# A change to a kernel

A Trainium2 kernel in Tile. Each change is traced through the code before it is run; then its result is given, and at the end why.

## The inputs

From the reference program:

~~~python
D_MODEL = 1024
BATCH = 1
SEQ = 256
DEPTH = 1
HEAD_DIM = 64
NSA_HEADS = D_MODEL // (2 * HEAD_DIM)
NSA_KV_GROUPS = max(1, NSA_HEADS // 4)
NSA_HPG = NSA_HEADS // NSA_KV_GROUPS
NSA_CMP_LEN = 32
NSA_CMP_STRIDE = 16
NSA_CMP_HID = 128
NSA_SEL_BLOCK = 64
NSA_SEL_TOP = 16
NSA_WINDOW = 512
NSA_Q_CHUNK = 64
MOBA_HEADS = D_MODEL // (2 * HEAD_DIM)
MOBA_BLOCK = 256
MOBA_TOP = 3
MOBA_Q_CHUNK = 32
N_EXPERTS = 32
TOP_K = 4
D_FF = 1024
SWIGLU_LIMIT = 7.0
SWIGLU_ALPHA = 1.702
MOE_BLOCK = 128
EPS = 1e-6
NEG = -1e30
FORCE_SCORE = 1e4
NSA_W = NSA_HEADS * HEAD_DIM
NSA_KV_W = NSA_KV_GROUPS * HEAD_DIM
MOBA_W = MOBA_HEADS * HEAD_DIM
MIX_W = NSA_W + MOBA_W
IN_WIDTHS = (NSA_W, NSA_KV_W, NSA_KV_W, NSA_KV_W, NSA_KV_W, NSA_KV_W, NSA_KV_W,
             3 * NSA_HEADS, MOBA_W, MOBA_W, MOBA_W)
IN_W = sum(IN_WIDTHS)
_gather_blocks = jax.vmap(jax.vmap(lambda blocks, idx: blocks[idx]))
DEPTH_2 = 2
N_META = 16
N_MIXERS = 2
SB_HEADS = 16
Q_BLOCK = 128
LRU_BLOCKS = 8
def setup_inputs(seed=0):
    out = dict(first_inputs(seed))
    for name, value in second_inputs(seed + 1).items():
        if name != "x":
            out[name + "_2"] = value
    return out
def setup_inputs(seed=0):
    import zlib
    import numpy as np
    out = dict(_drawn_inputs(seed))
    spreads = {}
    factors = {'ada_b': 2.932,
     'ln1_g': 8.0,
     'ln2_g': 4.435,
     'nsa_q_gain': 8.0,
     'nsa_k_gain': 8.0,
     'nsa_cmp_pos': 3.545,
     'moba_q_gain': 8.0,
     'moba_k_gain': 8.0,
     'router_b': 3.46,
     'exp_b1': 8.0,
     'exp_b2': 42.502,
     'norm_mix_2': 3.074,
     'lru_conv_b_2': 49.584,
     'lru_b_rg_2': 200.0,
     'lru_b_ig_2': 163.539,
     'norm_final_2': 23.533,
     'norm_mlp_2': 6.531}
    for name, (base, spread) in spreads.items():
        noise = np.random.default_rng([zlib.crc32(name.encode()), seed]).standard_normal(out[name].shape)
        drawn = base * np.exp(spread * noise) if base else spread * noise
        out[name] = jnp.asarray(drawn.astype(out[name].dtype))
    for name, factor in factors.items():
        out[name] = (out[name] * factor).astype(out[name].dtype)
    return out
~~~

## The kernel

This version passes the check below. Parts that the changes do not touch are left out, as marked.

~~~python
from contextlib import ExitStack
import numpy as np
import concourse.bass as bass
from concourse import mybir
F32 = mybir.dt.float32
F32R = mybir.dt.float32r
BF16 = mybir.dt.bfloat16
I32 = mybir.dt.int32
U32 = mybir.dt.uint32
AF = mybir.ActivationFunctionType
ALU = mybir.AluOpType
AX = mybir.AxisListType
ET = mybir.EngineType
PSUM = bass.MemoryType.PSUM
NEG = -1.0e30
EPS = 1e-6
S = 256
META = 16
NT = META + S
N_EXP = 32
N_WIDE = 2
N_FIRST = 2
LNEXP = "natural_log_exp_and_others"
def _consts():
    k = np.arange(128)
    a = np.arange(32)
    keep, once = {}, {}
    keep["ident"] = np.eye(128)
    keep["mean"] = np.full((128, 128), 1.0 / 1024)
    sel = np.zeros((128, 48))
# ... lines 31 to 69 left out
    once["keyrow"] = np.tile(ko, (128, 1))
# ... lines 71 to 73 left out
    once["caprow"] = np.tile(np.where(a < N_EXP - N_WIDE, 64.0, 128.0), (128, 1))
# ... lines 75 to 101 left out
    return off, np.ascontiguousarray(np.concatenate(cols, axis=1)), np.ascontiguousarray(x0)
class Stream:
    def __init__(self, nc, raw, spl, depth, ahead, cut):
        self.nc, self.raw, self.spl = nc, raw, spl
        self.items, self.units, self.raws = [], [], []
        self.left, self.tiles, self.done = [], {}, {}
        self.base = self.n_load = self.n_split = self.n_get = self.n_raw = 0
        self.ahead, self.cut = ahead, cut
        self.limit = self.hold = None
        self.bufs = [(lambda: raw.tile([128, 2048], F32, name="wraw", tag="wraw"), None, -1)] * depth
    def widen(self, places, until):
        self.bufs = [(p, until, -1) for p in places] + self.bufs
# ... lines 114 to 138 left out
    def split_to(self, n):
        nc = self.nc
        while self.n_split < min(n, len(self.units) if self.hold is None else self.hold):
            u = self.n_split
            i, view = self.units[u]
            if i >= self.n_load:
                break
            src = view(self.tiles[i])
            w = self.spl.tile([128, 2, 1024], F32R, name="wsp", tag="wsp")
            hi, lo = w[:, 0], w[:, 1]
            sh = src.shape
            hv, lv, lr = hi, lo, hi.bitcast(F32)
            if len(sh) == 3:
                hv, lv, lr = (x.rearrange("p (a b) -> p a b", a=sh[1]) for x in (hv, lv, lr))
            elif len(sh) == 4:
                hv, lv, lr = (x.rearrange("p (a b c) -> p a b c", a=sh[1], b=sh[2]) for x in (hv, lv, lr))
            nc.scalar.copy(out=hv, in_=src)
            e = nc.gpsimd if self.cut[u % len(self.cut)] == "P" else nc.vector
            e.tensor_tensor(out=lv, in0=src, in1=lr, op=ALU.subtract)
            self.done[u] = (hi, lo)
            self.n_split += 1
            self.left[i] -= 1
            if self.left[i] == 0:
                del self.tiles[i]
                self.pump()
# ... lines 164 to 168 left out
    def get_raw(self):
        i = self.raws[self.n_raw]
        self.n_raw += 1
        def used():
            self.left[i] = 0
            del self.tiles[i]
            self.pump()
        return self.tiles[i], used
# ... lines 177 to 190 left out
class Ker:
    def __init__(self, ctx, tc, A, coff, tap=None):
        self.ctx, self.tc, self.nc, self.A = ctx, tc, tc.nc, A
# ... lines 194 to 196 left out
    def pool(self, name, bufs=1, space=None, ctx=None):
# ... lines 198 to 211 left out
    def later(self, f, now=False):
        self.soon.append(f)
        if now:
            self.flush()
    def flush(self, keep=0):
        while len(self.soon) > keep:
            self.soon.pop(0)()
# ... lines 219 to 221 left out
    def mm3(self, o, wh, wl, xh, xl, first, last):
        mm = self.nc.tensor.matmul
        mm(o, lhsT=wh, rhs=xh, start=first, stop=False)
        mm(o, lhsT=wh, rhs=xl, start=False, stop=False)
        mm(o, lhsT=wl, rhs=xh, start=False, stop=last)
    def rsqrt(self, out, ms, tmp, tmp2, e=None):
        nc = self.nc
        p = out.shape[0]
        v = e or nc.vector
        nc.scalar.activation(out=out, in_=ms, func=AF.Ln, bias=self.eps[:p])
        nc.vector.tensor_scalar(out=tmp2, in0=ms, scalar1=EPS, scalar2=None, op0=ALU.add)
        nc.scalar.activation(out=out, in_=out, func=AF.Exp, scale=-0.5)
        v.tensor_tensor(out=tmp, in0=out, in1=out, op=ALU.mult)
        v.tensor_tensor(out=tmp, in0=tmp, in1=tmp2, op=ALU.mult)
        v.tensor_scalar(out=tmp, in0=tmp, scalar1=-0.5, scalar2=1.5, op0=ALU.mult, op1=ALU.add)
        v.tensor_tensor(out=out, in0=out, in1=tmp, op=ALU.mult)
    def square_in(self, k, src, n):
        nc = self.nc
        if k == 0:
            self.ss = self.ps_m.tile([128, 512], F32, name="ss", tag="ss", bufs=1)
        sq = self.tmp.tile([128, NT], F32, name="sq", tag="sq")
        nc.scalar.activation(out=sq[:, :n], in_=src, func=AF.Square)
        ss = self.ss
        self.later(lambda: nc.tensor.matmul(ss[:, :n], lhsT=self.c("mean"), rhs=sq[:, :n], start=(k == 0), stop=(k == 7)),
                   k == 7)
    def ar(self, tag, shape, dt, name):
        return self.arena.tile(shape, dt, name=name, tag="ar_" + tag)
    def widen(self, tags, until):
        self.st.widen([lambda t=t: self.ar(t, [128, 2048], F32, "wraw_" + t) for t in tags], until)
    def widen_split(self, until):
        st = self.st
        st.widen([lambda: st.spl.tile([128, 2048], F32, name="wraw_s", tag="wsp") for _ in range(5)], until)
    def setup(self):
        nc, A = self.nc, self.A
# ... lines 256 to 262 left out
        def c(name):
            o, n = self.koff[name]
            return self.cst[:, o:o + n]
# ... lines 266 to 268 left out
        self.mod = self.vec[:, o:o + 48]
# ... lines 270 to 275 left out
    def queue_pre(self):
        A, st = self.A, self.st
        ada = A["ada_w"][0]
        def add_ada(s, q):
            st.add([(_v("p (k n) -> p k n", k=2),
                     ada[q * 256:q * 256 + 256, s * 1024:s * 1024 + 1024].rearrange("(k p) n -> p k n", p=128))], ["raw"])
        rest = [(s, q) for s in (2, 4, 3, 5) for q in range(4)]
        def more(n=1):
# ... lines 284 to 293 stand in the diff
            st.add([(lambda t, g=g: t.rearrange("p (k g r) -> p k g r", k=8, g=2)[:, :, g], src[:, :, g, c * 128:c * 128 + 128])
                    for g in range(2)],
                   [lambda t, m=m: t.rearrange("p (k g r) -> p k g r", k=8, g=2)[:, :, :, m * 64:m * 64 + 64]
                    for m in range(2)])
# ... lines 298 to 317 left out
            st.add([(lambda t, b=b: t.rearrange("p (k n) -> p k n", k=4)[64 * b:64 * b + 64],
                     wo[256 * b:256 * b + 256, cs].rearrange("(k p) n -> p k n", p=64)) for b in range(2)],
                   [lambda t, m=m: t.rearrange("p (k n) -> p k n", k=4)[:, :, m * 256:m * 256 + 256] for m in range(2)])
            more()
# ... lines 322 to 365 stand in the diff
            if not self.side or (self.side[0][0] and st.raws[st.n_raw] not in st.tiles):
                break
            self.side.pop(0)[1]()
    def dense_t(self, m, xh, xl, n, evac, naux=1):
        wh, wl = (x.rearrange("p (k m) -> p k m", k=8) for x in self.st.get())
        ps = self.ps_d.tile([128, 512], F32, name="dps", tag="dps")
# ... lines 372 to 380 left out
    def dense_v(self, xh, xl, evac):
        mm = self.nc.tensor.matmul
        ps = [self.ps_d.tile([128, 512], F32, name="dps", tag="dps") for _ in range(2)]
# ... lines 384 to 397 left out
    def pre(self):
        nc, A, tc = self.nc, self.A, self.tc
        h = self.h
        X = slice(META, NT)
        ident = self.c("ident")
        with ExitStack() as ctx:
            pp = self.pp = self.pool("pre", ctx=ctx)
            self.ps_m = self.pool("ps_m", 1, PSUM, ctx=ctx)
            pa = self.pa = self.pool("ps_a", 1, PSUM, ctx=ctx)
            self.ps_d = self.pool("ps_d", 2, PSUM, ctx=ctx)
            oncet = self.ar("s5", [128, 2048], F32, "once")
            once = oncet[:, 0:A["once"].shape[1]]
            vvt = self.vvt = self.ar("b1", [128, 2048], F32, "vvt")
            self.k0, self.k1 = vvt[:, 1536:2048], oncet[:, 1536:2048]
# ... lines 412 to 418 left out
            def oc(name):
                o, n = self.ooff[name]
                return once[:, o:o + n]
            self.oc = oc
            cond = self.cond = pp.tile([128, 8], F32, name="cond")
# ... lines 424 to 426 left out
            nc.scalar.activation(out=cond, in_=cv, func=AF.Exp, scale=-1.0)
            nc.vector.tensor_scalar(out=cond, in0=cond, scalar1=1.0, scalar2=None, op0=ALU.add)
            nc.vector.reciprocal(out=cond, in_=cond)
            nc.vector.tensor_tensor(out=cond, in0=cond, in1=cv, op=ALU.mult)
            self.spread = self.ar("sg", [32, 16, 64], F32, "spread")
            nc.gpsimd.tensor_copy(out=self.spread, in_=ident[0:32, 0:16].unsqueeze(2).to_broadcast([32, 16, 64]))
            self.identb = self.cp.tile([128, 128], BF16, name="identb")
# ... lines 434 to 487 stand in the diff
            for k in range(8):
                sh = self.mod[:, k:k + 1]
                nc.scalar.activation(out=hh[:, k], in_=xT[:, k], func=AF.Identity, bias=sh)
# ... lines 491 to 499 stand in the diff
            self.route()
    def side_to(self, left):
        while len(self.side) > left:
            self.side.pop(0)[1]()
    def mixer(self, H, L):
# ... lines 505 to 508 left out
        nc, pp, oc, pa = self.nc, self.pp, self.oc, self.pa
        h = self.h
        X = slice(META, NT)
        ident = self.c("ident")
        nop = lambda: None
        zs = [self.ar("r0", [128, 8, S], F32, "z")]
        alibi = self.ar("s6", [128, 8, 384], BF16, "alibi")
        gh = pp.tile([128, 8, 24], F32R, name="gh")
        gl = pp.tile([128, 8, 24], F32R, name="gl")
        self.split(gh, gl, wg)
        w2dd = pp.tile([128, 2, 64], F32, name="w2dd")
        nc.gpsimd.tensor_copy(out=w2dd, in_=w2k[:, 0].unsqueeze(1).to_broadcast([128, 2, 64]))
        gain8 = pp.tile([128, 2], F32, name="gain8")
        for j, nm in enumerate(("nsa_q_gain", "moba_q_gain")):
# ... lines 523 to 533 left out
        def hid_part(i, q):
            def go():
                if q == 0:
                    state["hid"] = *self.st.get_raw(), self.ps_m.tile([128, 512], F32, name="hid", tag="m")
                w1, used, ps = state["hid"]
                w1 = w1.rearrange("p (l h) -> p l h", l=16)
                for l in range(4 * q, 4 * q + 4):
                    nc.tensor.matmul(ps[:, 0:31], lhsT=w1[:, l], rhs=kc[i][:, l], start=(l == 0), stop=(l == 15))
                if q == 3:
                    used()
                    hidden(i, ps)
            return go
        def hidden(i, ps):
            x = pp.tile([128, 2, 16], F32, name=f"hx{i}")
            t = pp.tile([128, 32], F32, name=f"ht{i}")
            e = pp.tile([128, 32], F32, name=f"he{i}")
# ... lines 550 to 563 left out
            hid.append(xf)
        kcbd = pp.tile([128, 32], F32, name="kcbd")
        kr = pp.tile([128, 4, 32], F32, name="kr")
        hd = pp.tile([128, 4, 32], F32, name="hd")
        def ckeys():
            ps = self.ps_m.tile([128, 512], F32, name="kcp", tag="m")
# ... lines 570 to 590 left out
        def ev_norm(group, i, n):
            def evac(m, ps):
# ... lines 593 to 597 left out
                sel = oc("hsel")[:, 30 - 2 * i:62 - 2 * i]
# ... lines 599 to 607 left out
        def scaled(group, i, gain):
            def go():
                t = zs[group][:, i]
                ps = self.ps_m.tile([128, 512], F32, name="hb", tag="m")
                nc.tensor.matmul(ps[:, 0:S], lhsT=self.spread[:, 2 * i:2 * i + 2].rearrange("p a b -> p (a b)"),
                                 rhs=state[group, "r"][:, 0], start=True, stop=True)
                nc.vector.scalar_tensor_tensor(out=t, in0=t, scalar=gain, in1=ps[:, 0:S], op0=ALU.mult, op1=ALU.mult)
# ... lines 615 to 680 left out
        def attend(n, t, q, k, v, heads, g, first, last):
            p, pt = aps[:, n % 2], pts[:, n % 2]
            st = {}
            def scores():
# ... lines 685 to 701 left out
                rs = m[:, 2, 0:4].rearrange("p (c a) -> p c a", c=2)
                for a in range(2):
                    for c, (o, n) in enumerate(((0, 128), (128, 256))):
                        nc.scalar.activation(out=p[:, a, o:o + n], in_=sp[:, a, o:o + n], func=AF.Exp,
                                             bias=ng[:, c, a:a + 1], accum_out=rs[:, c, a:a + 1])
            def soft():
                m = st["m"]
                rs = m[:, 2, 0:4].rearrange("p (c a) -> p c a", c=2)
                nc.vector.reciprocal(out=m[:, 2, 0:4], in_=m[:, 2, 0:4])
                if g is not None:
                    nc.vector.tensor_tensor(out=rs, in0=rs, in1=g, op=ALU.mult)
                for a in range(2):
                    for c, (o, n) in enumerate(((0, 128), (128, 256))):
                        nc.vector.tensor_scalar(out=p[:, a, o:o + n], in0=p[:, a, o:o + n], scalar1=rs[:, c, a:a + 1],
                                                scalar2=None, op0=ALU.mult)
            def turn():
                for a in range(2):
                    tp = (self.ps_m if a else pa).tile([128, 512], F32, name="tp", tag="m" if a else "tp")
                    for b in range(3):
                        nc.tensor.transpose(tp[:, b * 128:b * 128 + 128], p[:, a, b * 128:b * 128 + 128], ident)
                    if a:
                        nc.vector.tensor_copy(out=pt[:, a], in_=tp[:, 0:384])
                    else:
                        nc.scalar.copy(out=pt[:, a], in_=tp[:, 0:384])
            def values():
                if first:
                    ots[t] = self.ps_m.tile([128, 512], F32, name="ot", tag="ot", bufs=1)
                ot = ots[t]
                if first == "c":
                    nc.tensor.matmul(ot[:, 0:S], lhsT=vcz[:, t].rearrange("p g d -> p (g d)"), rhs=ptc, start=True, stop=False)
                for b, (o, n, q0) in enumerate(((0, 256, 0), (256, 128, 128))):
                    for a in range(2):
                        nc.tensor.matmul(ot[64 * a:64 * a + 64, q0:S], lhsT=v(a, b), rhs=pt[:, a, o:o + n],
                                         start=(first is True and b == 0), stop=(last and b == 1))
                if last:
                    self.split(self.oh[:, t], self.ol[:, t], ot[:, 0:S])
# ... lines 738 to 740 left out
        for t in range(4):
            hd2 = (t, t + 4)
            ats.append(attend(2 * t, t, qn[:, t], ksel, lambda a, b: vsw[:, b, 64 * a:64 * a + 64], hd2, gate(1, t), "c", False))
            ats.append(attend(2 * t + 1, t, qn[:, t], kwin, lambda a, b: vsw[:, b, 128 + 64 * a:192 + 64 * a], hd2, gate(2, t),
                              None, True))
        for t in range(4):
            ats.append(attend(8 + t, 4 + t, qm[:, t], kmo[:, t],
# ... lines 748 to 750 left out
        for i in range(n + 2):
            if i == 8:
                n_nsa = len(steps)
            if i >= 2:
                steps.append(ats[i - 2][2])
            if i < n:
                steps.append(ats[i][0])
# ... lines 758 to 762 left out
            steps.append(end)
        self.bg = [cvals, cscores, nop, csoft, nop, cturn] + steps[:n_nsa]
        self.st.cut = "P"
# ... lines 766 to 773 left out
            self.bg += rest[:1] + norms[:1]
            rest, norms = rest[1:], norms[1:]
        self.bg += steps[n_nsa + 1:]
        for i in range(2):
# ... lines 778 to 785 stand in the diff
                wh, wl = (x.rearrange("p (k m) -> p k m", k=4) for x in self.st.get())
                for j in range(2):
                    m = 2 * u + j
                    ms = slice(j * 128, j * 128 + 128)
                    ps = self.ps_d.tile([128, 512], F32, name="dps", tag="dps")
# ... lines 791 to 796 left out
                            self.fill()
                    self.aux()
                    nc.vector.scalar_tensor_tensor(out=h[:, m, X], in0=ps[:, :S], scalar=g1[:, m:m + 1], in1=h[:, m, X],
                                                   op0=ALU.mult, op1=ALU.add)
# ... lines 801 to 811 stand in the diff
        w_out_half(4, self.route_tile)
    def route_early(self):
        nc, A, pp, oc = self.nc, self.A, self.pp, self.oc
        ident = self.c("ident")
        a2 = self.a2 = self.cp.tile([128, 8], F32, name="a2")
        nc.vector.scalar_tensor_tensor(out=a2, in0=self.mod[:, 32:40], scalar=1.0, in1=self.V8("ln2_g"),
# ... lines 818 to 820 left out
        self.rwa = pp.tile([128, 8, 32], F32, name="rwa")
        nc.vector.tensor_tensor(out=self.rwa, in0=rw, in1=a2.unsqueeze(2).to_broadcast([128, 8, 32]), op=ALU.mult)
    def tables(self):
        nc, pp, oc = self.nc, self.pp, self.oc
# ... lines 825 to 828 left out
        self.before, self.onesb = cast("before", BF16, pp), cast("ones", BF16, pp)
# ... lines 830 to 834 left out
    def route_bias(self):
        nc, pp, oc = self.nc, self.pp, self.oc
# ... lines 837 to 839 left out
        nc.vector.tensor_tensor(out=t, in0=rw, in1=self.mod[:, 24:32].unsqueeze(2).to_broadcast([128, 8, 32]), op=ALU.mult)
        u = self.xn[:, 0, 256:288]
        nc.vector.tensor_reduce(out=u, in_=t.rearrange("p k e -> p e k"), axis=AX.X, op=ALU.add)
        nc.vector.scalar_tensor_tensor(out=u[0:32], in0=self.c("ident")[0:32, 0:32], scalar=self.V("rb")[0:32], in1=u[0:32],
                                       op0=ALU.mult, op1=ALU.add)
        self.lgb = pp.tile([128, 32], F32, name="lgbs")
        def spread():
            ps = self.ps_m.tile([128, 512], F32, name="lgb", tag="m")
# ... lines 848 to 850 left out
    def route_tile(self, m):
        nc = self.nc
        x = self.h[:, m, META:NT]
        if m == 0:
            self.ms = self.pp.tile([128, 2, 4], F32, name="ms")
            self.xn = self.ar("s2", [128, 2, 1024], F32, "xn")
            self.lt = self.ps_m.tile([128, 512], F32, name="lt", tag="ss", bufs=1)
            nat = self.pa.tile([128, 2, 512], F32, name="nat", tag="sc")
            self.nat = [[nat[:, 0], nat[:, 1]],
                        [self.pa.tile([128, 512], F32, name="nat", tag="tp"),
                         self.ps_m.tile([128, 512], F32, name="nat", tag="ot", bufs=1)]]
        def products():
# ... lines 863 to 866 left out
            for c in range(2):
                nc.tensor.transpose(self.nat[c][m // 4][:, m % 4 * 128:m % 4 * 128 + 128], x[:, c * 128:c * 128 + 128],
                                    self.c("ident"))
            if m in (3, 6, 7):
                o, n = {3: (0, 512), 6: (0, 384), 7: (384, 128)}[m]
                for c in range(2):
                    nc.scalar.activation(out=self.xn[:, c, 512:512 + n], in_=self.nat[c][m // 4][:, o:o + n], func=AF.Square, scale=2.0 ** -5,
                                         accum_out=self.ms[:, c, m // 3:m // 3 + 1] if m < 7 else self.ms[:, c, 0:1])
        self.later(products, m == 7)
        if m == 4:
            nc.scalar.copy(out=self.b1, in_=self.b1a)
            nc.gpsimd.tensor_tensor(out=self.b1[32:64], in0=self.b1a[32:64], in1=self.b1[32:64].bitcast(F32), op=ALU.subtract)
            self.widen(("s6",), self.known - 8)
        self.aux()
# ... lines 881 to 887 stand in the diff
        h = self.h
        X = slice(META, NT)
        ident = self.c("ident")
        self.widen(("s0",), self.known)
# ... lines 892 to 896 left out
        ms = pp.tile([128, 2], F32, name="mst")
        nc.vector.tensor_reduce(out=ms, in_=self.ms[:, :, 0:3], axis=AX.X, op=ALU.add)
        self.rsqrt(rn[:, 0], ms, rn[:, 1], rn[:, 2])
        lg = pp.tile([128, 2, 32], F32, name="lg")
        for c in range(2):
# ... lines 902 to 907 stand in the diff
        def rows(q, c, e):
            o = slice(q * 512, q * 512 + 512)
            r, hi, lo, x = rn[:, 0, c:c + 1], self.h2h[:, c, o], self.h2l[:, c, o], self.nat[c][q]
            if e is nc.scalar:
                e.activation(out=hi, in_=x, func=AF.Copy, scale=r)
            elif e is nc.vector:
                e.scalar_tensor_tensor(out=lo, in0=x, scalar=r, in1=hi.bitcast(F32), op0=ALU.mult, op1=ALU.subtract)
            else:
                nc.scalar.activation(out=xn[:, c, o], in_=x, func=AF.Copy, scale=r)
# ... lines 917 to 920 left out
        mx = pp.tile([128, 2, 8], F32, name="mx")
        ix = pp.tile([128, 2, 8], U32, name="ix")
        ixf = pp.tile([128, 2, 4], F32, name="ixf")
# ... lines 924 to 926 left out
        sel = pp.tile([128, 2, 32], BF16, name="sel")
# ... lines 928 to 936 left out
        nc.vector.tensor_tensor(out=eq, in0=iota[:, 0:32].unsqueeze(1).to_broadcast([128, 8, 32]),
                                in1=ixf.rearrange("p c j -> p (c j)").unsqueeze(2).to_broadcast([128, 8, 32]), op=ALU.is_equal)
        with nc.allow_low_precision("zeros and ones"):
            nc.vector.tensor_reduce(out=sel, in_=eq.rearrange("p (c j) e -> p c e j", c=2), axis=AX.X, op=ALU.add)
# ... lines 941 to 943 left out
        rk = self.ps_m.tile([128, 512], F32, name="rk", tag="ss", bufs=1)
        mm(rk[0:32, 96:97], lhsT=sel[:, 0], rhs=self.onesb[:, 0:1], start=True, stop=False)
        mm(rk[0:32, 96:97], lhsT=sel[:, 1], rhs=self.onesb[:, 0:1], start=False, stop=True)
        mm(rk[:, 64:96], lhsT=self.onesb, rhs=sel[:, 0], start=True, stop=False)
        mm(rk[:, 64:96], lhsT=self.onesb, rhs=sel[:, 1], start=False, stop=True)
        mm(rk[:, 0:32], lhsT=self.before, rhs=sel[:, 0], start=True, stop=True)
        mm(rk[:, 32:64], lhsT=self.onesb, rhs=sel[:, 0], start=True, stop=False)
        mm(rk[:, 32:64], lhsT=self.before, rhs=sel[:, 1], start=False, stop=True)
        kr = pp.tile([32, 32], F32, name="keyr")
        kc = pp.tile([32, 4], F32, name="keyc")
# ... lines 954 to 957 left out
        slot = pp.tile([128, 2, 32], F32, name="slot")
        nc.vector.scalar_tensor_tensor(out=slot, in0=rk[:, 0:64].rearrange("p (c e) -> p c e", c=2), scalar=1.0, in1=sel,
# ... lines 960 to 962 left out
        nc.vector.tensor_reduce(out=kc[:, 1:2], in_=kr, axis=AX.X, op=ALU.add)
# ... lines 964 to 966 left out
        ids = self.ps_d.tile([128, 512], F32, name="ids", tag="dps")
# ... lines 968 to 970 left out
        tp = self.ps_m.tile([128, 512], F32, name="slt", tag="m")
        for c in range(2):
            nc.tensor.transpose(tp[0:32, c * 128:c * 128 + 128], slot[:, c], ident)
        sT = self.sT = self.k1[0:32]
        nc.vector.tensor_copy(out=sT[:, 0:256], in_=tp[0:32, 0:256])
        ps = self.ps_d.tile([128, 512], F32, name="slp", tag="dps")
        for c in range(2):
            mm(ps[:, c * 32:c * 32 + 32], lhsT=sT[:, c * 128:c * 128 + 128], rhs=P, start=True, stop=True)
        self.slotp = mp.tile([128, 2, 32], F32, name="slotp")
        nc.vector.tensor_copy(out=self.slotp, in_=ps[:, 0:64].rearrange("p (c e) -> p c e", c=2))
        self.P2 = mp.tile([64, 32], F32R, name="P2")
        self.e2 = mp.tile([64, 32], F32R, name="e2")
        for j in range(2):
# ... lines 984 to 990 stand in the diff
        r = pool.tile([128, 2], F32, name="gr")
        nc.vector.reciprocal(out=r, in_=self.sm[:, 2:4])
        g = pool.tile([128, 2, 4], F32, name="gn")
        nc.vector.tensor_tensor(out=g, in0=self.g4, in1=r.unsqueeze(2).to_broadcast([128, 2, 4]), op=ALU.mult)
        eg = pool.tile([128, 8, 32], F32, name="geq")
        nc.vector.tensor_tensor(out=eg, in0=self.eq, in1=g.rearrange("p c j -> p (c j)").unsqueeze(2).to_broadcast([128, 8, 32]),
                                op=ALU.mult)
        G = pool.tile([128, 2, 32], F32, name="G")
        nc.vector.tensor_reduce(out=G, in_=eg.rearrange("p (c j) e -> p c e j", c=2), axis=AX.X, op=ALU.add)
        self.tap("G", G)
        return G
    def gates_t(self, G, ps):
        for c in range(2):
            self.nc.tensor.transpose(ps[0:32, c * 128:c * 128 + 128], G[:, c], self.c("ident"))
        return ps[0:32, 0:256]
    def gate_steps(self):
# ... lines 1007 to 1009 left out
        sg0 = self.ar("sg", [32, 512], F32, "sg0")
        gates = []
        def by_token():
            gates.append(self.gates(self.ep))
# ... lines 1014 to 1023 left out
        def bias2(m):
            def go():
                pb = self.pm.tile([128, 512], F32, name="pb", tag="m")
                nc.tensor.matmul(pb[:, 0:S], lhsT=self.b2[:, m * 128:m * 128 + 128], rhs=self.GT, start=True, stop=True)
                nc.vector.scalar_tensor_tensor(out=self.h[:, m, META:NT], in0=pb[:, 0:S], scalar=self.mod[:, 40 + m:41 + m],
                                               in1=self.h[:, m, META:NT], op0=ALU.mult, op1=ALU.add)
            return go
        def beyond():
# ... lines 1032 to 1034 left out
            nc.vector.tensor_reduce(out=kc[:, 0:1], in_=kr, axis=AX.X, op=ALU.add)
            ov = self.ov = mp.tile([32, S], F32, name="ov")
            nc.vector.tensor_scalar(out=ov, in0=self.sT[:, 0:256], scalar1=kc[:, 0:1], scalar2=None, op0=ALU.is_ge)
            nc.vector.tensor_reduce(out=kc[:, 1:2], in_=ov, axis=AX.X, op=ALU.add)
# ... lines 1039 to 1046 left out
    def overflow(self):
        nc, A, tc = self.nc, self.A, self.tc
        h = self.h
        X = slice(META, NT)
        n = nc.values_load(self.nov[0:1, 0:1], min_val=0, max_val=1024, skip_runtime_bounds_check_because="a count of tokens")
        with tc.If(n > 0):
            ep, pm = self.ep, self.pm
            h2 = self.ar("s2", [128, 8, S], F32, "h2")
            xr = self.ar("s1", [128, 2, 1024], F32, "ovr")
            nc.vector.tensor_tensor(out=xr, in0=self.h2h.bitcast(F32), in1=self.h2l.bitcast(F32), op=ALU.add)
            for k in range(8):
                rb = pm.tile([128, 512], F32, name="ovt", tag="m")
                for c in range(2):
                    nc.tensor.transpose(rb[:, c * 128:c * 128 + 128], xr[:, c, k * 128:k * 128 + 128], self.c("ident"))
                nc.scalar.activation(out=h2[:, k], in_=rb[:, 0:S], func=AF.Identity, bias=self.mod[:, 24 + k:25 + k],
                                     scale=self.a2[:, k:k + 1])
# ... lines 1063 to 1106 left out
        A, st = self.A, self.st
        st.hold = len(st.units)
# ... lines 1109 to 1138 left out
    def moe(self):
        nc, tc = self.nc, self.tc
        with ExitStack() as ctx:
# ... lines 1142 to 1152 left out
            for i in range(n + 1):
                if i < n:
# ... lines 1155 to 1163 left out
                    first, second = self.act_steps(self.jobs[i], ctxs[i])
# ... lines 1165 to 1181 left out
    def gather(self, gi):
# ... lines 1183 to 1187 left out
        sel = self.ep.tile([128, 2, 256], F32R, name="S", tag="S")
# ... lines 1189 to 1196 left out
        def tile(k):
            def go():
                g = self.pm.tile([128, 512], F32, name="gp", tag="m")[:, 0:tot]
                ks = slice(k * 128, k * 128 + 128)
                for i, x in enumerate((self.h2h, self.h2l)):
                    for c in range(2):
                        nc.tensor.matmul(g, lhsT=x[:, c, ks], rhs=sel[:, c, 0:tot], start=(i == c == 0), stop=(i == c == 1))
                nc.vector.tensor_scalar(out=xs[:, k, 0:tot], in0=g, scalar1=self.a2[:, k:k + 1],
                                        scalar2=self.mod[:, 24 + k:25 + k], op0=ALU.mult, op1=ALU.add)
            return go
# ... lines 1207 to 1235 left out
    def act_steps(self, job, c):
# ... lines 1237 to 1245 left out
        def fold(*ns):
            def go():
                os = [(g, l)[n // 2][R, (n % 2) * 512:(n % 2) * 512 + 512] for n in ns]
                for n, o in zip(ns, os):
                    nc.scalar.copy(out=o, in_=u[n][64:128])
                for n, o in zip(ns, os):
                    nc.vector.tensor_tensor(out=o, in0=u[n][R], in1=o, op=ALU.add)
# ... lines 1253 to 1265 left out
            st = c["st"] = ep.tile([128, S], F32R, name="st", tag="st", bufs=2)
# ... lines 1267 to 1273 left out
        def turn(q):
            def go():
                if q == 0:
                    c["at"] = self.ar("b1" if job is self.jobs[-1] else "s6", [128, 8, 128], F32, "at")
                n = 8 if C == 64 else 4
                t = self.pm.tile([128, 512], F32, name="at_ps", tag="m")
                for k in range(n):
                    kk = q * n + k
                    nc.tensor.transpose(t[:, k * C:k * C + C], l[R, kk * 128:kk * 128 + 128], self.c("ident")[R, R])
                tv = t.rearrange("p (k s) -> p k s", k=n)
                nc.scalar.copy(out=c["at"][:, q * n:q * n + n, 0:C], in_=tv)
# ... lines 1285 to 1294 left out
    def mm2(self, job, c):
# ... lines 1296 to 1304 left out
        at = c["at"]
        mm = nc.tensor.matmul
        for q in range(4):
            w, used = self.st.get_raw()
# ... lines 1309 to 1324 left out
        st = c["st"]
        h = self.h
        def combine(q):
            def go():
                if job is self.jobs[-1] and q == 2:
                    ps = self.pu.tile([128, 2, 512], F32, name="cb", tag="y")[:, 0]
                else:
                    ps = self.pm.tile([128, 512], F32, name="cb", tag="m")
                for m2 in range(2):
                    m = 2 * q + m2
                    o = ps[:, m2 * 256:m2 * 256 + 256]
                    mm(o, lhsT=yh[:, m * 128:m * 128 + 128], rhs=st, start=True, stop=False)
                    mm(o, lhsT=yl[:, m * 128:m * 128 + 128], rhs=st, start=False, stop=True)
                for m2 in range(2):
                    m = 2 * q + m2
                    o = ps[:, m2 * 256:m2 * 256 + 256]
                    nc.vector.scalar_tensor_tensor(out=h[:, m, META:NT], in0=o, scalar=self.mod[:, 40 + m:41 + m],
                                                   in1=h[:, m, META:NT], op0=ALU.mult, op1=ALU.add)
# ... lines 1343 to 1345 left out
        A, st = self.A, self.st
# ... lines 1347 to 1368 left out
    def post(self):
        nc = self.nc
        A = self.A
# ... lines 1372 to 1378 left out
    def norm_in(self, name, j, n, by_token=False):
# ... lines 1380 to 1382 left out
        self.ss = self.ps_m.tile([128, 512], F32, name="ss", tag="ss", bufs=1)
        ss, sums = self.ss, []
        pend = []
        def norm(k, src, part=None):
# ... lines 1387 to 1404 left out
            if part == 1:
# ... lines 1406 to 1410 left out
                acc = sums[0]
# ... lines 1412 to 1416 left out
            else:
                acc = self.pc.tile([128, NT], F32, name="sq", tag="nsum", bufs=2)[:, :n]
# ... lines 1419 to 1425 left out
            def total():
                if not by_token:
                    nc.tensor.matmul(ss[:, :n], lhsT=mean, rhs=acc, start=True, stop=True)
                    return
                for c in range(2):
                    nc.tensor.matmul(ss[:, c:c + 1], lhsT=acc[:, c * 128:c * 128 + 128], rhs=mean[:, 0:1], start=True,
                                     stop=True)
# ... lines 1433 to 1435 left out
    def factors(self, n, power):
        nc = self.nc
        rs = self.pc.tile([128, NT], F32, name="rs")[:, :n]
# ... lines 1439 to 1441 left out
    def dense(self, tiles, n, evac, start=None, x=None, at=(0, 5), hold=False):
        hi, lo = x or (self.hi, self.lo)
        held = None
        if x:
            tiles = list(tiles)
            two = [([w.rearrange("p (k m) -> p k m", k=8) for w in self.st.get()],
                    self.ps_d.tile([128, 512], F32, name="dps", tag="dps")) for _ in range(2)]
# ... lines 1449 to 1457 left out
            ps = self.ps_d.tile([128, 512], F32, name="dps", tag="dps")
# ... lines 1459 to 1476 left out
            ps = [self.ps_d.tile([128, 512], F32, name="dps", tag="dps") for _ in range(2)]
# ... lines 1478 to 1492 left out
                ps = self.ps_d.tile([128, 512], F32, name="dps", tag="dps")
# ... lines 1494 to 1501 left out
    def sb_steps(self, t):
# ... lines 1503 to 1505 left out
        st = {}
        mm = nc.tensor.matmul
        parts = {"b": ([128, 2, 128], 128), "a": ([128, 2, 256], 128), "m": ([128, NT], 32)}
# ... lines 1509 to 1517 left out
            nc.tensor.transpose(tr[:, 0:128], vT[:, META:META + 128], self.c("ident"))
            nc.tensor.transpose(tr[:, 128:256], vT[:, META + 128:NT], self.c("ident"))
# ... lines 1520 to 1523 left out
        def bank(x):
            shape, p = parts[x]
            z = self.ps_o.tile(shape, F32, name="z" + x, tag="z" + x, bufs=1)
            z = st["z" + x] = z[:p]
            st["f" + x] = z if x == "m" else z.rearrange("p a b -> p (a b)")
            return z
# ... lines 1530 to 1602 left out
        def values():
            v, wa, wb, wm = st["v"], st["wa"], st["wb"], st["wm"]
            ot = self.ps_m.tile([128, 512], F32, name="ot", tag="ss", bufs=1)[:, 0:NT]
# ... lines 1606 to 1658 left out
                    nc.vector.scalar_tensor_tensor(out=qT, in0=ps, scalar=0.125, in1=f["rs"], op0=ALU.mult, op1=ALU.mult)
# ... lines 1660 to 1666 left out
                    nc.vector.tensor_tensor(out=x, in0=ps, in1=f["rs"], op=ALU.mult)
# ... lines 1668 to 1755 left out
                nc.vector.tensor_tensor(out=r[:, 3:3 + NT], in0=ps, in1=f["rs"], op=ALU.mult)
# ... lines 1757 to 1790 left out
                nc.vector.tensor_tensor(out=gt[:, m], in0=ps[:, META:NT], in1=f["rs"][:, META:NT], op=ALU.mult)
# ... lines 1792 to 1818 left out
        self.mlp(h, 1, META, S, last=True)
# ... lines 1820 to 1829 left out
        ps = [ps_f.tile([128, 512], F32, name=f"f{i}", bufs=1) for i in range(4)]
# ... lines 1831 to 1872 left out
def build(ctx, tc, A, coff, tap=None, stages=("pre", "moe", "post")):
# ... lines 1874 to 1877 left out
        K.st = Stream(nc, K.pool("raw", 4), K.pool("spl", 5), 4, 4, "PPD")
# ... lines 1879 to 1891 left out
def kernel(**inputs):
# ... lines 1893 to 1897 left out
    (koff, keep), (ooff, once) = _consts()
# ... lines 1899 to 1901 left out
    arrays, A = {}, {}
    for name, a in list(inputs.items()) + [("keep", keep), ("once", once), ("vecs", vecs), ("x0", x0)]:
        a = np.ascontiguousarray(a)
        arrays[f"in_{name}"] = a
        A[name] = nc.dram_tensor(f"in_{name}", a.shape, mybir.dt.from_np(a.dtype), kind="ExternalInput").ap()
    A["out"] = nc.dram_tensor("out_0", (1, S, 1024), F32, kind="ExternalOutput").ap()
# ... lines 1908 to 1912 left out
~~~

## The check

Each version is built for the chip and then run in the instruction-level simulator with its race detector on. The run must end, and the outputs must be finite and agree with the reference within bounds. A version can fail by a data race, a semaphore race, a deadlock, NaN or inf, wrong values, a read of memory that it has not written, or a refusal by the build. The simulator fills memory that was never written with NaN and refuses most reads of bytes that still belong to an earlier tile. Tile gives a tile its slot at its first write; tiles of one tag take their slots in the order in which the code first writes them, while other ready work may be reordered; a deadlock over slots is found when the kernel is built.

## Change 1, to the kernel above

~~~diff
--- before.py
+++ after.py
@@ -284,10 +284,11 @@
             for _ in range(n):
                 add_ada(*rest.pop(0))
         w = A["w_in"][0]
-        for s in (1, 0):
-            for q in range(4):
-                add_ada(s, q)
+        for q in range(4):
+            add_ada(1, q)
         add_cols(st, w, 512, 256)
+        for q in range(4):
+            add_ada(0, q)
         cw = A["nsa_cmp_w1"][0]
         for c in range(2):
             src = w[:, 0:512].rearrange("(k p) (g r) -> p k g r", p=128, g=2)
@@ -322,44 +323,41 @@
         for c in range(2):
             add_half(st, wo[:, c * 512:c * 512 + 512], 512, 512)
         more(len(rest))
-    def ada(self, s, acc, pool, tag, first=0):
+    def ada(self, s, whole=None):
         nc = self.nc
-        accs = [acc]
-        def part(k):
+        st, parts = {}, []
+        def bank(name):
+            pool, tag = whole or self.ada_bank
+            return pool.tile([128, 512], F32, name=name, tag=tag)
+        def part(q):
             def go():
-                if k % 2 == 0:
-                    self.ada_t = self.st.get_raw()
-                t, used = self.ada_t
-                w = t[:, (k % 2) * 1024:(k % 2) * 1024 + 1024]
-                if k in (1, 3, 5) and self.mid is not None:
-                    b, t = self.mid[:, 0], self.mid[:, 1]
-                    nc.scalar.activation(out=t if len(accs) > 1 else b, in_=w, func=AF.Copy, scale=self.cond[:, k:k + 1])
-                    if len(accs) > 1:
-                        nc.gpsimd.tensor_tensor(out=b, in0=b, in1=t, op=ALU.add)
-                    else:
-                        accs.append(b)
-                elif k == first:
-                    nc.vector.tensor_scalar(out=acc, in0=w, scalar1=self.cond[:, k:k + 1], scalar2=None, op0=ALU.mult)
-                else:
-                    nc.vector.scalar_tensor_tensor(out=acc, in0=w, scalar=self.cond[:, k:k + 1], in1=acc,
-                                                   op0=ALU.mult, op1=ALU.add)
-                if k % 2:
-                    used()
+                t, used = self.st.get_raw()
+                if q == 0 or not whole:
+                    st["ps"] = bank("adap")
+                ps = st["ps"][:, 0:256]
+                for i in range(2):
+                    c = self.cond[:, 2 * q + i:2 * q + i + 1].to_broadcast([128, 32])
+                    for j in range(4):
+                        o = i * 1024 + j * 256
+                        nc.tensor.matmul(ps[32 * j:32 * j + 32], lhsT=c, rhs=t[:, o:o + 256],
+                                         start=(i == 0 and (q == 0 or not whole)), stop=(i == 1 and (q == 3 or not whole)))
+                used()
+                if whole and q < 3:
+                    return
+                x = self.acc[:, s % 2, q]
+                nc.vector.tensor_copy(out=x, in_=ps)
+                parts.append(x)
             return go
-        def total(i):
-            def go():
-                ps = pool.tile([128, 512], F32, name="adat", tag=tag)
-                if len(accs) > 1:
-                    nc.vector.tensor_tensor(out=acc, in0=acc, in1=accs.pop(), op=ALU.add)
-                for m in range(4):
-                    nc.tensor.transpose(ps[:, m * 128:m * 128 + 128], acc[:, i * 512 + m * 128:i * 512 + m * 128 + 128],
-                                        self.c("ident"))
-                t = self.pp.tile([128, 4], F32, name="adas", tag="adas", bufs=2)
-                nc.vector.tensor_reduce(out=t, in_=ps.rearrange("p (m n) -> p m n", m=4), axis=AX.X, op=ALU.add)
-                m4 = self.mod[:, 8 * s + 4 * i:8 * s + 4 * i + 4]
-                nc.vector.tensor_tensor(out=m4, in0=t, in1=m4, op=ALU.add)
-            return go
-        return [part(k) for k in range(8)] + [total(i) for i in range(2)]
+        def total():
+            ps = bank("adat")
+            sel = self.c("ident").rearrange("p (j a) -> p j a", j=4)[:, :, 0]
+            for b in range(2):
+                for i, x in enumerate(parts):
+                    nc.tensor.matmul(ps[:, 4 * b:4 * b + 4], lhsT=x[:, b * 128:b * 128 + 128], rhs=sel, start=(i == 0),
+                                     stop=(i == len(parts) - 1))
+            m8 = self.mod[:, 8 * s:8 * s + 8].rearrange("p (j b) -> p b j", b=2)
+            nc.vector.tensor_tensor(out=m8, in0=ps[:, 0:8].rearrange("p (b j) -> p b j", b=2), in1=m8, op=ALU.add)
+        return [part(q) for q in range(4)] + [total]
     def aux(self, n=1):
         st = self.st
         for _ in range(n):
@@ -434,54 +432,25 @@
             nc.gpsimd.tensor_copy(out=self.identb, in_=ident)
             for k in range(8):
                 self.square_in(k, h[:, k, X], S)
-            self.mid = None
-            acc2 = self.ar("s4", [128, 2, 1024], F32, "acc")
-            acc = [acc2[:, i] for i in range(2)]
-            s1, s0 = self.ada(1, acc[0], self.ps_d, "dps"), self.ada(0, acc[1], self.ps_d, "dps", 2)
-            mid = [self.ar("s6", [128, 1024], F32, "mid"), vvt[:, 0:1024]]
-            def by_scalar(k):
-                def go():
-                    if k == 0:
-                        self.ada_t = self.st.get_raw()
-                    t, used = self.ada_t
-                    nc.scalar.activation(out=mid[k], in_=t[:, k * 1024:k * 1024 + 1024], func=AF.Copy, scale=self.cond[:, k:k + 1])
-                    if k:
-                        used()
-                        nc.gpsimd.tensor_tensor(out=mid[0], in0=mid[0], in1=mid[1], op=ALU.add)
-                return go
-            s0 = [by_scalar(0), by_scalar(1)] + s0[2:]
-            for f in s1[0:4]:
-                f()
+            self.acc = self.ar("s4", [128, 2, 4, 256], F32, "acc")
+            s1, s0 = self.ada(1, (pa, "tp")), self.ada(0, (self.ps_m, "ot"))
             rs = pp.tile([128, 3, S], F32, name="rs1", tag="hr")
-            self.rsqrt(rs[:, 0], self.ss[:, :S], rs[:, 1], rs[:, 2], nc.gpsimd)
+            self.rsqrt(rs[:, 0], self.ss[:, :S], rs[:, 1], rs[:, 2])
             xT = self.ar("s1", [128, 8, S], F32, "xs1")
             for k in range(8):
-                nc.gpsimd.tensor_tensor(out=xT[:, k], in0=h[:, k, X], in1=rs[:, 0], op=ALU.mult)
-            for f in s1[4:]:
+                nc.vector.tensor_tensor(out=xT[:, k], in0=h[:, k, X], in1=rs[:, 0], op=ALU.mult)
+            for f in s1:
                 f()
+            nc.sync.dma_start(out=once, in_=A["once"])
             a1 = pp.tile([128, 8], F32, name="a1")
             nc.vector.scalar_tensor_tensor(out=a1, in0=self.mod[:, 8:16], scalar=1.0, in1=self.V8("ln1_g"),
                                            op0=ALU.add, op1=ALU.mult)
-            for f in s0[0:2]:
-                f()
             for k in range(8):
                 nc.scalar.activation(out=xT[:, k], in_=xT[:, k], func=AF.Copy, scale=a1[:, k:k + 1])
-            for f in s0[2:4]:
-                f()
-            nc.vector.tensor_tensor(out=acc[1], in0=acc[1], in1=mid[0], op=ALU.add)
-            for f in s0[4:6]:
-                f()
-            nc.sync.dma_start(out=once, in_=A["once"])
-            self.st.split_to(1)
-            t, used = self.st.get_raw()
-            for i in range(2):
-                for k in (6, 7):
-                    a = acc[1][:, i * 512:i * 512 + 512]
-                    o = (k - 6) * 1024 + i * 512
-                    nc.vector.scalar_tensor_tensor(out=a, in0=t[:, o:o + 512], scalar=self.cond[:, k:k + 1], in1=a,
-                                                   op0=ALU.mult, op1=ALU.add)
-            used()
-            for f in s0[8:]:
+            self.st.cut = "D"
+            self.st.split_to(2)
+            self.st.cut = "PPD"
+            for f in s0:
                 f()
             hh = self.ar("s2", [128, 8, S], F32R, "hh")
             hl = self.ar("s3", [128, 8, S], F32R, "hl")
@@ -491,9 +460,9 @@
                 nc.vector.scalar_tensor_tensor(out=hl[:, k], in0=xT[:, k], scalar=sh, in1=hh[:, k].bitcast(F32),
                                                op0=ALU.add, op1=ALU.subtract)
             self.side = []
-            for s, a in ((2, 0), (4, 1), (3, 0), (5, 1)):
-                self.side += [(k in (0, 2, 4, 6), f) for k, f in enumerate(self.ada(s, acc[a], self.ps_m, "m"))]
-            self.side.insert(-2, (False, lambda: None))
+            self.ada_bank = pa, "tp"
+            for s in (2, 4, 3, 5):
+                self.side += [(k < 4, f) for k, f in enumerate(self.ada(s))]
             self.mixer(lambda k: hh[:, k], lambda k: hl[:, k])
             self.tap("oh", self.oh)
             self.tap("x1T", h)
@@ -778,8 +747,7 @@
             self.dense_v(H, L, lambda c, ps, i=i: nc.scalar.copy(out=vm[:, c, i * 256:i * 256 + 256], in_=ps))
         while state.get("done", -1) < 3:
             self.fill()
-        self.mid = self.ar("s3", [128, 2, 1024], F32, "mid2")
-        self.side_to(28)
+        self.side_to(15)
         g1 = self.mod[:, 16:24]
         def w_out_half(t0, after):
             for u in range(4):
@@ -801,11 +769,12 @@
                     after(m)
         w_out_half(0, lambda m: None)
         self.fill(len(self.bg))
-        self.side_to(21)
+        self.side_to(10)
         self.b1a = self.ar("s6", [64, 2048], F32, "b1a")
         for j in range(2):
             nc.sync.dma_start(out=self.b1a[32 * j:32 * j + 32], in_=self.A["exp_b1"][0])
         self.b1 = self.ar("b1", [64, 2048], F32R, "b1")
+        self.ada_bank = self.ps_m, "m"
         self.route_early()
         self.widen(("r0", "r1", "r2", "r3"), self.post_first)
         self.st.cut = "DP"
@@ -881,7 +850,7 @@
         if m > 3:
             self.st.cut = "P"
         if m == 5:
-            self.side_to(11)
+            self.side_to(5)
             self.route_bias()
     def route(self):
         nc, A, tc, pp, oc = self.nc, self.A, self.tc, self.pp, self.oc
@@ -902,6 +871,7 @@
             nc.vector.scalar_tensor_tensor(out=lg[:, c], in0=self.lt[:, 32 * c:32 * c + 32], scalar=rn[:, 0, c:c + 1],
                                            in1=self.lgb, op0=ALU.mult, op1=ALU.add)
         self.tap("lg", lg)
+        self.side_to(0)
         self.h2h = self.ar("s3", [128, 2, 1024], F32R, "h2h")
         self.h2l = self.ar("s4", [128, 2, 1024], F32R, "h2l")
         xn = self.xn
@@ -984,7 +954,6 @@
             js = slice(32 * j, 32 * j + 32)
             nc.gpsimd.tensor_copy(out=self.P2[js], in_=P)
             nc.gpsimd.tensor_copy(out=self.e2[js], in_=ident[js, js])
-        self.side_to(0)
         self.st.limit = None
     def gates(self, pool):
         nc = self.nc
~~~

### Trace

1. The hunks, in order.
- `queue_pre`: the item order becomes ada(1) ×4, `add_cols(w, 512, 256)`, ada(0) ×4; raw pool tag `wraw`.
- `ada`: the multiply-add chain becomes fp32 matmuls into `ps[32j:32j+32, 0:256]`, a copy to `self.acc[:, s % 2, q]`, and `total`, which sums through `sel` into `self.mod`. The list shrinks from 10 to 5 steps.
- `pre`: `acc` is [128,2,4,256] under `ar_s4`; s1 uses `pa`/"tp", s0 uses `ps_m`/"ot"; `rsqrt` and `xT` move to VectorE; the `once` DMA moves up; `split_to(2)`; `mid` goes; `side` has 20 entries; `ada_bank` is new.
- `mixer`: `mid2` goes; `side_to` 28→15 and 21→10; `ada_bank` becomes `ps_m`/"m".
- `route_tile`: `side_to` 11→5.
- `route`: `side_to(0)` moves from the end to just before `h2h` and `h2l`.

2. Values of `part`. Item q holds `t[p, i*1024+n] = ada[q*256+i*128+p, s*1024+n]`, and `cond[:, 2q+i]` is the matching chunk, as `cond[:, k]` was. `out[32j+a, n] = Σp cond[p]·t[p, i*1024+j*256+n]` for all 32 values of a. Offsets for i=0 are 0, 256, 512, 768, and for i=1 1024 to 1792; the last ends at 2048, the tile's width. Partition 32j holds output columns j*256 to j*256+255.

3. Values of `total`. `sel[p, j] = ident[p, 32j]`, so `ps[m, 4b+j] = Σq x_q[32j, b*128+m]`, which is column (2j+b)*128+m. The old layout put column c*128+m at `mod[m, 8s+c]`. `m8[p, b, j]` is `mod[p, 8s+2j+b]`, and the PSUM view `[p, b, j]` is column 4b+j. The indices agree: j=3, b=1 gives chunk 7 from column 7.

4. Do the written-bits survive? The Trainium skill, "PSUM — Partial Sum Buffer", states that a starting matmul clears the bits of its bank only on the quadrants it writes, and leaves the data. The four j groups each write 32 partitions from 32j, one quadrant each, so the start at j=1 leaves the bits of j=0 set.
- Whole mode: start at q=0, i=0; stop at q=3, i=1; one tile `st["ps"]` throughout; one part, stored at `acc[:, s%2, 3]`.
- Side mode: a fresh tile per q, start at i=0, stop at i=1.
- `total`: group b=0 (columns 0:4) ends before the start of b=1, which clears bits only. Columns 0:8 are all written before the read.
All four j matmuls read operands from partition 0, so they share one row tile, and the warning about different row tiles in one bank does not apply.

5. Operand legality. The outputs are fp32 in PSUM at partitions 0, 32, 64 and 96; the Trainium skill, "TensorE: Matmul & The Clock Gate", names 0/32/64/96 as tile positions, set by the output's start partition, and measures a 4×4 packing. `rhs` is F32 [128,256], `lhsT` F32 [128,32]. `sel` steps 32 elements inside its row, and dim 0 alone gives partitions. The copy and the final add run on VectorE with one PSUM input each. The stationary operand `to_broadcast([128, 32])` has step 0; whether a weight load takes that, the Trainium skill does not say. This point stays open, with no rule against it and none for it.

6. PSUM space. Tags "tp" in `pa` and "ot", "m" in `ps_m` exist already with shape [128,512]; the pools have `bufs` 1. The banks are ss, m, ot, sc (2), tp, dps (2), eight in all, unchanged. SBUF: `acc` is 2·4·256·4 = 8192 bytes, the same as the old [128,2,1024].

7. Slot deadlock on "tp"? s1 writes `adap` in q=0 to 3, copies it at q=3, then `total` takes `adat` of the same tag. `adat` needs the slot released by the copy, which depends only on the earlier matmuls. s0 does the same on "ot", finished before any `ots[t]`. A side step writes its tile and reads it within the same call. In `turn` the "tp" tile is written and copied in one call too, so interleaving holds no slot open. From `route_tile(0)` of the second half, `nat` takes "tp" and is read until `rows` in `route`; `self.ada_bank = self.ps_m, "m"` stands before that, and `bank` reads `ada_bank` at call time. The ten remaining steps therefore use "m".

8. Does a side step fall inside a long-lived "m" tile? `hid` holds "m" over four `hid_part` calls, but in that phase `ada_bank` is "tp". After the switch, the printed "m" users (`lgb`, `slt`) come after or between whole steps: `slt` follows the moved `side_to(0)`. No overlap appears in the printed lines.

9. Counts of `side`. The old list had 41 entries: 28 left meant s=2 done plus three parts, 21 meant s=2 and s=4, 11 meant s=3 as well. The new list has 20: 15 left is s=2, 10 is s=4, 5 is s=3, 0 is s=5. `g1 = mod[:,16:24]` follows `side_to(15)`; `a2` from `mod[:,32:40]` follows `side_to(10)`; `route_bias` with `mod[:,24:32]` follows `side_to(5)`; `mod[:,40:48]` is read in `moe`. The flags `k < 4` mark the four `get_raw` steps, and the raw order (2,4,3,5) matches `rest`.

10. Reuse of `acc` halves. s=2 and s=4 both use half 0, s=3 and s=5 half 1. The list runs s=2's `total` before s=4's first copy, so the read precedes the overwrite in program order, and Tile tracks that. Each `total` reads only `parts`, each written on all 128 partitions.

11. Tag `ar_s4`. `h2l` takes the slot of `acc`. `side_to(0)` now stands before `h2l` is made, so every access to `acc` is traced before the first write of `h2l`, and none depends on it. Forcing s=5 earlier needs its raw items loaded; the old position forced them within the same `route`, also before `st.limit = None`, with no printed `get` between. `pump` is left out. If a side step were still left there, the move would close a cycle rather than open one.

12. Stream order in `pre`. s1 consumes items 0 to 3, each `used()` pumping the next load. `split_to(2)` splits item 4, both of its units, if loaded, and breaks otherwise. s0 then takes items 5 to 8: after four `used()` calls, with depth 4, items 4 to 7 can be held, and item 8 must be pumped before q=3. The body of `pump` is left out. `cut = "D"` picks VectorE by `cut[u % 1]`.

13. Removed and moved work. `mid`, `mid2` and `self.mid` have no remaining printed reader; removing them frees `ar_s6` and `ar_s3` sooner. `rsqrt` with `e=None` uses VectorE, which may read `self.ss` in PSUM. `xT` has two SBUF inputs from partition 0. The `once` DMA moves earlier, ahead of all its former readers, and is the first write of its tag. No explicit semaphore is added or removed.

14. Weighing. No fault follows from the printed lines. The riskiest new access is the four interleaved accumulation groups in one bank, closed by `ps[32 * j:32 * j + 32]`, one quadrant each; next is `acc` against `h2l`, closed by the moved `self.side_to(0)`. A build refusal of the step-0 `lhsT` is the leading possible fault, a slot cycle through unseen lines the second. The forecast is a pass.

Verdict before the run: it passes the check (chance of passing: 72 in 100).

### Result

The version passed the check. It also gave the right result on a Trainium2 chip.

## Why change 1 passed

A near version deadlocked:

~~~text
DeadlockException: Deadlock detected!
Tile adap_470 (needed by I-471, InstMatmult from kernel.py::339) is waiting for a slot of tag 'm' of pool 'ps_m' (bufs=1); all of that tag's slots are held by hid_465.
Tile wraw_513 (needed by I-514, InstDMACopy from kernel.py::136) is waiting for a slot of tag 'wraw' (without tag= or offset=, a tile's tag is its name) of pool 'raw' (bufs=4); all of that tag's slots are held by wraw_240, wraw_431, wraw_433, wraw_511.
If the tiles on a line above must be live at the same time, raise bufs= for their tag or give some of them another tag.
  line 1872, in kernel: with _tile.TileContext(nc) as tc:
~~~

From that version to this one (the hunks that bear on the fault; 3 others are left out):

~~~diff
--- before.py
+++ after.py
@@ -324,12 +324,15 @@
             add_half(st, wo[:, c * 512:c * 512 + 512], 512, 512)
         more(len(rest))
-    def ada(self, s, pool, tag, whole=False):
+    def ada(self, s, whole=None):
         nc = self.nc
         st, parts = {}, []
+        def bank(name):
+            pool, tag = whole or self.ada_bank
+            return pool.tile([128, 512], F32, name=name, tag=tag)
         def part(q):
             def go():
                 t, used = self.st.get_raw()
                 if q == 0 or not whole:
-                    st["ps"] = pool.tile([128, 512], F32, name="adap", tag=tag)
+                    st["ps"] = bank("adap")
                 ps = st["ps"][:, 0:256]
                 for i in range(2):
@@ -347,5 +350,5 @@
             return go
         def total():
-            ps = pool.tile([128, 512], F32, name="adat", tag=tag)
+            ps = bank("adat")
             sel = self.c("ident").rearrange("p (j a) -> p j a", j=4)[:, :, 0]
             for b in range(2):
@@ -458,6 +461,7 @@
                                                op0=ALU.add, op1=ALU.subtract)
             self.side = []
+            self.ada_bank = pa, "tp"
             for s in (2, 4, 3, 5):
-                self.side += [(k < 4, f) for k, f in enumerate(self.ada(s, self.ps_m, "m"))]
+                self.side += [(k < 4, f) for k, f in enumerate(self.ada(s))]
             self.mixer(lambda k: hh[:, k], lambda k: hl[:, k])
             self.tap("oh", self.oh)
@@ -771,4 +775,5 @@
             nc.sync.dma_start(out=self.b1a[32 * j:32 * j + 32], in_=self.A["exp_b1"][0])
         self.b1 = self.ar("b1", [64, 2048], F32R, "b1")
+        self.ada_bank = self.ps_m, "m"
         self.route_early()
         self.widen(("r0", "r1", "r2", "r3"), self.post_first)
~~~

The weakest place was the PSUM tag of the side steps. Every `part` of a side `ada` now takes a PSUM tile, where the old code took one only in `total`. In the near version that tile came from `self.ada(s, self.ps_m, "m")`. Tag "m" has one slot, and `hid_part` takes it at `q == 0` and holds it across four separate calls.

The message names the pair: `adap_470` waits for a slot of "m", held by `hid_465`. It also shows `wraw_513` waiting, with all four `wraw` slots held. The likely cycle: `hid` is released only after `hidden(i, ps)` reads it, and those calls were traced after the `adap` step and depend on work stuck behind it. The message does not print that link. Tile found this while building, so no program existed.

The rule comes from the message: two tiles live together need more `bufs` or different tags. The passing version sets `self.ada_bank = pa, "tp"` while `hid` runs, and `bank` reads it at call time. `self.ada_bank = self.ps_m, "m"` switches back before `nat` takes "tp" and holds it until `rows`. The old kernel also used "m" for `adat`, but only in two steps of ten; likely none fell inside `hid`. Whether the moved `self.side_to(0)` is needed alone: not run.

The trace in hindsight. Steps 7 and 8 decided it: `hid` holds "m" over four calls while `ada_bank` is "tp", which is exactly the pair the near version's message names. Step 14 ranked the four quadrant groups and `acc` against `h2l` as riskiest, and did not name this closed hazard. The doubt of step 5, the step-0 `lhsT`, is settled for this kernel by the build and the chip run. Steps 11 and 12 rested on the left-out `pump`. Step 8 covered only the printed users of "m". Step 7's "ten remaining steps" is an upper bound: `self.side_to(10)` leaves at most ten, and `self.aux()` in `w_out_half` may have run more of them on "tp" before the switch. Step 11's claim that the move closes a cycle has no run of its own.

To carry over. When a change makes deferred steps take a tile from a one-slot PSUM tag, list every tile of that tag held across several calls, and check that no deferred step can be traced inside that span. Check again in each phase, since the free tag may change.
